# A change to a kernel

A Trainium2 kernel in raw Bass for eight cores. Each change is traced through the code before it is run; then its result is given, and at the end why.

## The inputs

From the reference program:

~~~python
D_MODEL = 1024
BATCH = 8
SEQ = 4096
DEPTH = 1
ATT_HEAD_DIM = 128
ATT_GROUPS = ((128, 1), (512, 4), (2048, 16))
ATT_N_GROUPS = 3
ATT_KV_HEADS = 4
ATT_Q_HEADS = ATT_N_GROUPS * ATT_KV_HEADS
ATT_Q_WIDTH = ATT_Q_HEADS * ATT_HEAD_DIM
ATT_KV_WIDTH = ATT_KV_HEADS * ATT_HEAD_DIM
ATT_BLOCK = 128
ROPE_THETA = 10000.0
M_HEADS = 4
M_HEAD_DIM = 256
M_WIDTH = M_HEADS * M_HEAD_DIM
M_CONV = 4
M_CHUNK = 128
IN_WIDTH = ATT_Q_WIDTH + 3 * ATT_KV_WIDTH + 3 * M_WIDTH + 2 * D_MODEL
LN_EPS = 1e-5
def setup_inputs(seed: int = 0) -> dict:
    key = jax.random.key(seed)
    ks = jax.random.split(key, 24)
    f32 = jnp.float32
    beta = (8.0 * DEPTH) ** -0.25
    def nrm(k, shape, scale):
        return jax.random.normal(k, shape, f32) * scale
    x = jax.random.normal(ks[0], (BATCH, SEQ, D_MODEL), f32)
    c = jax.random.normal(ks[1], (BATCH, D_MODEL), f32)
    offset = jax.random.randint(ks[2], (BATCH, 1), 0, 1024, dtype=jnp.int32)
    positions = (jnp.arange(SEQ, dtype=jnp.int32)[None, :] + offset).astype(jnp.int32)
    w_ada = nrm(ks[3], (DEPTH, D_MODEL, 3 * D_MODEL), D_MODEL ** -0.5)
    b_ada = nrm(ks[4], (DEPTH, 3 * D_MODEL), 0.02)
    w_in = nrm(ks[5], (DEPTH, D_MODEL, IN_WIDTH), D_MODEL ** -0.5)
    conv_w = nrm(ks[6], (DEPTH, M_CONV, M_WIDTH), M_CONV ** -0.5)
    conv_b = nrm(ks[7], (DEPTH, M_WIDTH), 0.02)
    w_qm = nrm(ks[8], (DEPTH, M_HEADS, M_HEAD_DIM, M_HEAD_DIM), M_HEAD_DIM ** -0.5)
    w_km = nrm(ks[9], (DEPTH, M_HEADS, M_HEAD_DIM, M_HEAD_DIM), M_HEAD_DIM ** -0.5)
    w_vm = nrm(ks[10], (DEPTH, M_HEADS, M_HEAD_DIM, M_HEAD_DIM), M_HEAD_DIM ** -0.5)
    w_if = nrm(ks[11], (DEPTH, 3 * M_WIDTH, 2 * M_HEADS), (3 * M_WIDTH) ** -0.5)
    b_i = nrm(ks[12], (DEPTH, M_HEADS), 0.1)
    b_f = 3.0 + nrm(ks[13], (DEPTH, M_HEADS), 0.5)
    b_if = jnp.concatenate([b_i, b_f], axis=-1)
    mh_norm_w = 1.0 + nrm(ks[14], (DEPTH, M_WIDTH), 0.02)
    skip_m = 1.0 + nrm(ks[15], (DEPTH, M_WIDTH), 0.02)
    w_pa = nrm(ks[16], (DEPTH, ATT_KV_WIDTH, D_MODEL), beta * ATT_KV_WIDTH ** -0.5)
    w_pm = nrm(ks[17], (DEPTH, M_WIDTH, D_MODEL), beta * M_WIDTH ** -0.5)
    w_out = nrm(ks[18], (DEPTH, D_MODEL, D_MODEL), beta * D_MODEL ** -0.5)
    ln_g = 1.0 + nrm(ks[19], (DEPTH, D_MODEL), 0.02)
    ln_b = nrm(ks[20], (DEPTH, D_MODEL), 0.02)
    return {'x': x, 'c': c, 'positions': positions, 'w_ada': w_ada, 'b_ada': b_ada,
            'w_in': w_in, 'conv_w': conv_w, 'conv_b': conv_b, 'w_qm': w_qm, 'w_km': w_km,
            'w_vm': w_vm, 'w_if': w_if, 'b_if': b_if, 'mh_norm_w': mh_norm_w, 'skip_m': skip_m,
            'w_pa': w_pa, 'w_pm': w_pm, 'w_out': w_out, 'ln_g': ln_g, 'ln_b': ln_b}
~~~

## The kernel

This version passes the check below. Parts that the changes do not touch are left out, as marked.

~~~python
import numpy as np
from contextlib import ExitStack
import concourse.bass as bass
import concourse.mybir as mybir
from concourse.bass_utils import run_bass_kernel_spmd
F32 = mybir.dt.float32
BF16 = mybir.dt.bfloat16
I32 = mybir.dt.int32
AF = mybir.ActivationFunctionType
ALU = mybir.AluOpType
AX = mybir.AxisListType
P = 128
D = 1024
BLK = 512
S_LEN = 4096
NBLK = S_LEN // BLK
NTILE = S_LEN // P
HALF = S_LEN // 2
# ... lines 19 to 29 left out
CK_XM0, CK_XM1, CK_ZM0, CK_ZM1, CK_ZA, CK_OM0, CK_OM1, \
    CK_GA0, CK_GA1, CK_GM0, CK_GM1, CK_PA, CK_PM0, CK_PM1, CK_OUT0, CK_OUT1 = range(16)
NCHUNK = 16
W_IN_COL = (6, 7, 8, 9, 5, 10, 11, 12, 13, 14, 15)
# ... lines 34 to 48 left out
        return [], [("GATE", q - 10)]
    return [("XM", 0, q - 2)] if q > 1 else [], []
def rope_due(n):
    return n - 2 if n > 33 or n < 32 and n % 16 > 1 else None
def chunk_fill(a, t):
# ... lines 54 to 60 stand in the diff
        for part in stage0_keys(a):
            names += part
    for st in range(NSTAGE):
        for q in range(12):
            for part in slot_keys(st, q):
                names += part
    order = [(key, "D" if key[0] in ("QK", "GATE") else "A") for key in names]
    for a in range(NBLK):
        if a:
# ... lines 70 to 77 stand in the diff
            order += [(key, "D" if key[0] == "OUT" else "A") for key in keys if key is not None]
        order += [(("PA", a, j), "D") for j in range(8)]
        if a + 1 < NBLK:
            order += [(("XM", a + 1, j), "A") for j in range(8)]
    order += [(("PM", NBLK - 1, j), "D") for j in range(8)]
    order += [(("OUT", NBLK - 1, c, t), "D") for c in range(2) for t in range(4)]
    pos, emptier, count = {}, [], []
    n = {"A": 0, "D": 0}
    for i, (key, eng) in enumerate(order):
# ... lines 87 to 92 left out
LAST_OF_CHUNK = {
    CK_ZA: lambda a: ("ZA", a, 3),
    CK_XM0: lambda a: ("XM", a, 3), CK_XM1: lambda a: ("XM", a, 7), CK_ZM0: lambda a: ("ZM", a, 3),
    CK_ZM1: lambda a: ("ZM", a, 7), CK_OM0: lambda a: ("OM", a, 0, 3), CK_OM1: lambda a: ("OM", a, 1, 3),
    CK_GA0: lambda a: ("GA", a, 3), CK_GA1: lambda a: ("GA", a, 7), CK_GM0: lambda a: ("GM", a, 3),
    CK_GM1: lambda a: ("GM", a, 7), CK_PA: lambda a: ("PA", a, 7), CK_PM0: lambda a: ("PM", a, 3),
    CK_PM1: lambda a: ("PM", a, 7), CK_OUT0: lambda a: ("OUT", a, 0, 3), CK_OUT1: lambda a: ("OUT", a, 1, 3),
}
def weight_order():
    seq = [(0, CK_XM0), (0, CK_XM1)]
    for a in range(NBLK):
        if a:
# ... lines 105 to 112 stand in the diff
W_SEQ = weight_order()
W_POS = {key: i for i, key in enumerate(W_SEQ)}
def w_buf(i):
    return i % 2
def att_tile(g, st, q, jj):
    h, half = divmod(st, 2)
    krow = 4 if h % 2 == 0 else 0
    grp, j4 = divmod(q, 4)
    kt, kt0 = g.QK[half][:, krow, :], g.QK[0][:, krow, :]
    if grp == 0:
        t = 4 * j4 + jj
        own, first, back = slice(t * P, (t + 1) * P), t == 0, slice(15 * P, 16 * P)
        both = slice((t - 1) * P, (t + 1) * P)
        vi, vprev = t, 15
    elif grp == 1:
        own, first, back = slice(j4 * BLK + jj, (j4 + 1) * BLK, 4), j4 == 0, slice(3 * BLK + jj, HALF, 4)
        both = slice((j4 - 1) * BLK + jj, (j4 + 1) * BLK, 4)
        vi, vprev = 16 + 4 * j4 + jj, 16 + 12 + jj
    else:
        c = 4 * j4 + jj
        own, first, back = slice(c, HALF, 16), True, slice(c, HALF, 16)
        both = None
        vi, vprev = 32 + c, 32 + c
    queries = g.QK[half][:, 1 + grp, own]
    v_own = g.Vr[st % 3][:, vi, :]
    if not first:
        step = 4 if grp == 1 else 1
        return queries, kt[:, own], v_own, kt[:, both], None, g.Vr[st % 3][:, vi - step, :]
    if half:
        return queries, kt[:, own], v_own, None, kt0[:, back], g.Vr[(st - 1) % 3][:, vprev, :]
    return queries, kt[:, own], v_own, None, None, None
def lacks_before(st, q, jj):
    grp, j4 = divmod(q, 4)
    return st % 2 == 0 and (grp == 2 or (grp == 1 and j4 == 0) or (grp == 0 and j4 == 0 and jj == 0))
class Names:
    pass
def build_nc():
# ... lines 150 to 152 left out
    def din(name, shape, dt=F32):
        return nc.dram_tensor(name, list(shape), dt, kind="ExternalInput").ap()
# ... lines 155 to 184 left out
    g.vd = nc.dram_tensor("vd", [4, S_LEN, 128], BF16).ap()
    g.hd = nc.dram_tensor("hd", [NBLK, P, 8, BLK], BF16).ap()
# ... lines 187 to 199 left out
    g.ident_b = sb("ident_b", [P, 128], BF16)
# ... lines 201 to 229 left out
    g.QK = [sb("QK%d" % i, [P, 5, HALF], BF16) for i in range(2)]
    after_QK = place["at"]
    v_at = place["at"]
    g.Vr = [sb("Vr%d" % i, [P, 48, 128], BF16) for i in range(3)]
# ... lines 234 to 245 left out
    qk_bytes = 5 * HALF * 2
# ... lines 247 to 251 left out
    g.vst = [g.QK[i][:, 0, :].rearrange("p (r c) -> p r c", r=4) for i in range(2)]
# ... lines 253 to 279 left out
    g.hT = sb("hT", [P, 8, BLK], BF16)
# ... lines 281 to 286 left out
    gmT = sb("gmT", [P, 8, BLK], BF16)
# ... lines 288 to 293 left out
    g.og = g.zs
    g.ogT = sb("ogT", [P, 4, BLK], BF16)
    g.yminT = sb("yminT", [P, 8, BLK], BF16)
# ... lines 297 to 300 left out
    g.xcT = sb("xcT", [P, 8, BLK], BF16)
    g.zmT = sb("zmT", [P, 8, BLK], BF16)
    g.om = sb("om", [P, 4, D], BF16)
    g.qkmT = [sb("qmT", [P, 8, BLK], BF16), sb("kmT", [P, 8, BLK], BF16)]
# ... lines 305 to 321 left out
    g.gT = [sb("gaT", [P, 8, BLK], BF16), gmT]
    g.mT = sb("mT", [P, 8, BLK], BF16)
    g.xr = [sb("xr%d" % i, [P, D], F32) for i in range(4)]
# ... lines 325 to 328 left out
    with ExitStack() as st:
        def sem(name):
            return st.enter_context(nc.semaphore(name))
        g.b012 = st.enter_context(nc.psum_tensor("b012", [P, 1536], F32))
        g.b3 = st.enter_context(nc.psum_tensor("b3", [P, 512], F32))
        g.pj = [st.enter_context(nc.psum_tensor("pj%d" % i, [P, 512], F32)) for i in range(2)]
        g.tA = st.enter_context(nc.psum_tensor("tA", [P, 1024], BF16))
        g.tB = st.enter_context(nc.psum_tensor("tB", [P, 1024], BF16))
        s.const = [sem("d_const%d" % i) for i in range(14)]
# ... lines 338 to 342 left out
        s.wst = [sem("d_wst%d" % i) for i in range(2)]
        s.wqk = [sem("d_wqk%d" % i) for i in range(4)]
        s.wv = sem("d_wv")
        s.xt = [sem("d_xt%d" % i) for i in range(XT_RING)]
# ... lines 347 to 352 stand in the diff
        s.xr = [sem("d_xr%d" % i) for i in range(4)]
        s.y = [sem("d_y%d" % i) for i in range(4)]
        s.ada = sem("pe_ada")
        s.gsl = sem("pe_gate_slice")
# ... lines 357 to 361 left out
        s.pv = sem("pe_pv")
        s.ogt = sem("pe_ogt")
# ... lines 364 to 372 left out
        s.apj = sem("act_pj")
# ... lines 374 to 378 left out
        s.ogc = sem("act_ogc")
# ... lines 380 to 392 left out
        s.sma = sem("dve_masked")
# ... lines 394 to 399 left out
        s.dh = sem("dve_h")
# ... lines 401 to 403 left out
        s.dfin = sem("dve_final")
# ... lines 405 to 430 left out
def tensor_program(e, g, s):
    def room(key):
        i = POS[key] - 2
        if i >= 0:
            e.wait_ge(s.apj if EMPTIER[i] == "A" else s.dpj, COUNT[i])
        return ring_bank(g, key)
    def weights(a, ck):
        i = W_POS[(a, ck)]
        e.wait_ge(s.wst[w_buf(i)], 16 * (i // 2 + 1))
        return g.wst[w_buf(i)]
    def project(key, w, c0, lhs_tokens=None):
        ps = room(key)
        for k in range(8):
            if lhs_tokens is None:
                m = e.matmul(ps, w[:, k, c0:c0 + 128], g.hT[:, k, :], start=k == 0, stop=k == 7)
            else:
                m = e.matmul(ps, g.hT[:, k, lhs_tokens], w[:, k, :], start=k == 0, stop=k == 7)
        m.then_inc(s.pj)
# ... lines 449 to 456 left out
    def v_tile(a, r):
        if r == 0:
            e.wait_ge(s.apj, COUNT[POS[("X", a, 7)]])
# ... lines 460 to 462 left out
        for k in range(8):
            m = e.matmul(ps, g.hT_all[:, k, a * BLK + r:(a + 1) * BLK:4], g.wst[1][:, k, :], start=k == 0, stop=k == 7)
        m.then_inc(s.pj)
    def rope_transposes(n):
# ... lines 467 to 469 left out
        for i in range(4):
            m = e.transpose(g.tB[:, n % 2 * 512 + i * 128:n % 2 * 512 + (i + 1) * 128],
                            g.qr[n % 3][:, i * 128:(i + 1) * 128], g.ident_b[:])
        m.then_inc(s.tq)
    def qk_tile(n):
        h, t = divmod(n, 32)
# ... lines 476 to 498 left out
    def fold(mi):
# ... lines 500 to 503 left out
        for j in range(8):
            h, dc = divmod(j, 2)
# ... lines 506 to 510 left out
    def fill(keys):
        for key in keys:
            if key[0] == "X":
                x_tile(key[1], key[2])
            elif key[0] == "V":
                v_tile(key[1], key[2])
            elif key[0] == "QK":
                qk_tile(key[1])
            elif key[0] == "GATE":
                gate_tile(key[1])
            else:
                if key[2] == 0:
                    e.wait_ge(s.hT, 16)
                project(key, weights(0, CK_XM0 + key[2] // 4), key[2] % 4 * 128)
    e.wait_ge(s.asilu, 1)
    for k in range(8):
# ... lines 527 to 531 left out
        m.then_inc(s.ada)
# ... lines 533 to 535 left out
    m.then_inc(s.ada)
# ... lines 537 to 548 left out
    m.then_inc(s.ada)
    rope_transposes(14)
    rope_transposes(15)
    def scores(G):
        st, q = divmod(G, 12)
# ... lines 554 to 557 left out
        for jj in range(4):
            pr = 2 * G + jj // 2
            if jj % 2 == 0 and pr > 2:
                e.wait_ge(s.sma, 2 * (pr - 2))
# ... lines 562 to 571 left out
    def p_transposes(G):
        st, q = divmod(G, 12)
        e.wait_ge(s.ex, 4 * G + 4)
        e.wait_ge(s.pc, G)
        for jj in range(4):
            for part in range(2):
                if part == 0 and lacks_before(st, q, jj):
                    continue
                m = e.transpose(g.tA[:, (4 * part + jj) * 128:(4 * part + jj + 1) * 128],
                                g.Pb[G % 2][:, jj, part * 128:(part + 1) * 128], g.ident_b[:])
        m.then_inc(s.tp)
# ... lines 583 to 589 stand in the diff
            _, _, v_own, _, _, v_before = att_tile(g, st, q, jj)
            out = g.b3[:, jj * 128:(jj + 1) * 128]
            if v_before is not None:
                e.matmul(out, g.PT[G % 2][:, jj, :], v_before, start=True, stop=False)
            m = e.matmul(out, g.PT[G % 2][:, 4 + jj, :], v_own, start=v_before is None, stop=True)
        m.then_inc(s.pv)
    scores(0)
    for G in range(NQUAD):
# ... lines 598 to 609 stand in the diff
            rope_transposes(30)
            rope_transposes(31)
    values(NQUAD - 1)
    e.wait_ge(s.oe, NQUAD)
    def chunk_tiles(name, ck, a, first):
        w = weights(a, ck)
        for jj in range(4):
            project((name, a, first + jj), w, jj * 128)
    def pm_tiles(a):
        e.wait_ge(s.em, 16 * (a + 1))
        for c in range(2):
            w = weights(a, CK_PM0 + c)
# ... lines 622 to 626 left out
    def out_half(key, part):
# ... lines 628 to 630 left out
        w = weights(a, CK_OUT0 + c)
# ... lines 632 to 636 left out
    def gate_half(key, part):
        name, a, j = key
        w = weights(a, (CK_GA0 if name == "GA" else CK_GM0) + j // 4)
# ... lines 640 to 644 left out
    def fill_half(key, part):
        if key is None:
            return
        if key[0] == "OUT":
# ... lines 649 to 651 left out
    def qkm_tiles(a, lo, hi):
        for i in range(lo, hi):
            h, ec, m_ = i // 4, i // 2 % 2, i % 2
            ps = room(("QKM", a, i))
            wb = g.wk_b if m_ else g.wq_b
# ... lines 657 to 662 stand in the diff
        else:
            e.wait_ge(s.cst, 32 * a)
        for c in range(4):
            for j in range(8):
# ... lines 667 to 678 left out
    def chunk_inputs(a, t):
# ... lines 680 to 699 left out
        if t == 0:
            e.wait_ge(s.apj, COUNT[POS[("QKM", a, 15)]])
# ... lines 702 to 708 left out
    def state(a, t, h):
        ci = 4 * a + t
        tb = t % 2
        if h == 0:
            e.wait_ge(s.apj, COUNT[POS[("KM", a, t, 1)]])
# ... lines 714 to 723 left out
    def sums(a, t, h):
# ... lines 725 to 730 left out
        if n > 1:
            e.wait_ge(s.dh, 4 * (n - 1))
# ... lines 733 to 737 left out
    def chunk_steps(a, t):
        f = chunk_fill(a, t)
        for h in range(4):
            fill_half(f[2 + h // 2], h % 2)
            state(a, t, h)
# ... lines 743 to 759 stand in the diff
        for j in range(8):
            ps = room(("PA", a, j))
            for k in range(4):
                m = e.matmul(ps, w[:, k, j * 128:(j + 1) * 128], g.ogT[:, k, :], start=k == 0, stop=k == 3)
            m.then_inc(s.pj)
    def hidden_transposes(a, p):
# ... lines 766 to 769 left out
        for jj in range(2):
            for t in range(4):
                j = 2 * p + jj
                m = e.transpose(g.tA[:, jj * 512 + t * 128:jj * 512 + (t + 1) * 128],
                                g.hn[:, t, j * 128:(j + 1) * 128], g.ident_b[:])
        m.then_inc(s.ht)
    def xm_tiles(a, lo, hi):
        if lo == 0:
            e.wait_ge(s.hT, 16 * (a + 1))
        for j in range(lo, hi):
            project(("XM", a, j), weights(a, CK_XM0 + j // 4), j % 4 * 128)
    for i in range(3):
        e.wait_ge(s.wsmall[i], 16)
    for a in range(NBLK):
        if a:
            pm_tiles(a - 1)
        chunk_tiles("ZM", CK_ZM0, a, 0)
        chunk_tiles("ZM", CK_ZM1, a, 4)
# ... lines 788 to 799 stand in the diff
                e.wait_ge(s.dg, 17 * a + 2)
                e.transpose(g.b3[0:16, 128:256], g.gv4[:], g.ident_f).then_inc(s.gt)
            if i == 5:
                e.wait_ge(s.dg, 17 * a + 4)
                e.matmul(g.b3[:, 64:80], g.ones_f[0:16, :], g.mx16[0:16, 16:32], start=True, stop=True).then_inc(s.gt)
# ... lines 805 to 812 stand in the diff
            if a + 1 < NBLK:
                xm_tiles(a + 1, 2 * p, 2 * p + 2)
    pm_tiles(NBLK - 1)
    for c in range(2):
        for t in range(4):
            for part in range(2):
                out_half(("OUT", NBLK - 1, c, t), part)
def scalar_program(e, g, s):
    def full(key):
        e.wait_ge(s.pj, POS[key] + 1)
        return ring_bank(g, key)
# ... lines 824 to 830 left out
    def qk_copy(n):
        h, t = divmod(n, 32)
# ... lines 833 to 835 left out
        if n == 32:
            for i in range(4):
                e.wait_ge(s.vst[i], 16 * NBLK)
        e.wait_ge(s.tq, n + 1)
        e.copy(g.QK[t // 16][:, row:row + 4, t % 16 * P:(t % 16 + 1) * P],
               g.tB[:, n % 2 * 512:n % 2 * 512 + 512].rearrange("p (r j) -> p r j", r=4)).then_inc(s.cq)
    def xm_copy(a, j):
        if a and j == 0:
            e.wait_ge(s.halo_out, 8 * a)
        e.copy(g.xmT[:, j, 3:515], full(("XM", a, j))).then_inc(s.apj)
    def fill(keys):
        for key in keys:
            if key[0] == "X":
# ... lines 849 to 851 left out
                e.activation(g.hT_all[:, k, a * BLK:(a + 1) * BLK], full(key), AF.Identity,
                             bias=g.sh[:, k:k + 1], scale=g.sc1[:, k:k + 1]).then_inc(s.apj)
            elif key[0] == "V":
                _, a, r = key
                if r == 0 and a > 1:
                    for h in range(4):
                        e.wait_ge(s.vst[h], 16 * (a - 1))
                e.copy(g.vst[a % 2][:, r, :], full(key)).then_inc(s.apj)
            elif key[0] == "QK":
                if rope_due(key[1]) is not None:
                    qk_copy(rope_due(key[1]))
            elif key[0] == "XM":
                xm_copy(0, key[2])
        if keys and keys[-1][0] == "V" and keys[-1][2] == 3 and keys[-1][1] + 1 < NBLK:
            x_norm(keys[-1][1] + 1)
    e.wait_ge(s.const[3], 16)
    e.activation(g.siluc[:], g.cTs[:], AF.Silu).then_inc(s.asilu)
    for c in range(4):
        for i, dst in enumerate((g.sinT, g.cosT)):
            e.wait_ge(s.dang, 12 * c + 6 * (i + 1))
            e.activation(dst[:, 8 * c:8 * c + 8, :], g.angQ[:], AF.Sin).then_inc(s.trig)
    e.wait_ge(s.pset, 3)
    x_norm(0)
    for a in range(4):
        for part in stage0_keys(a):
            fill(part)
    qk_copy(14)
# ... lines 879 to 888 stand in the diff
    def p_copy(G):
        st, q = divmod(G, 12)
        lo = sum(lacks_before(st, q, jj) for jj in range(4))
        e.wait_ge(s.tp, G + 1)
        if G > 1:
            e.wait_ge(s.pv, G - 1)
        e.copy(g.PT[G % 2][:, lo:8, :], g.tA[:, lo * 128:1024].rearrange("p (t j) -> p t j", j=128)).then_inc(s.pc)
    def o_copy(G):
        e.wait_ge(s.pv, G + 1)
        e.copy(g.Ot[G % 4][:, :, 0:128], g.b3[:].rearrange("p (t j) -> p t j", j=128)).then_inc(s.oe)
# ... lines 899 to 912 stand in the diff
            qk_copy(30)
            qk_copy(31)
    o_copy(NQUAD - 1)
    def conv_silu(a, j):
        if a and j == 0:
            e.wait_ge(s.ae, 8 * a)
        e.wait_ge(s.cv, 32 * a + 4 * j + 4)
        e.activation(g.xcT[:, j, :], g.cacc[j % 2][:], AF.Silu, bias=g.convb[:, j:j + 1]).then_inc(s.axc)
    def zm_silu(a, j):
        if a and j == 0:
            e.wait_ge(s.em, 16 * a)
        e.activation(g.zmT[:, j, :], full(("ZM", a, j)), AF.Silu).then_inc(s.apj)
    def qkm_copy(a, i):
        if a and i == 0:
            e.wait_ge(s.num, 16 * a)
        h, ec, m_ = i // 4, i // 2 % 2, i % 2
        ps = full(("QKM", a, i))
        if m_ == 0:
# ... lines 931 to 936 stand in the diff
        name, a, j = key
        if a and j == 0:
            last = ("PA" if name == "GA" else "PM", a - 1, 7)
            e.wait_ge(s.dpj, COUNT[POS[last]])
        e.activation(g.gT[0 if name == "GA" else 1][:, j, :], full(key), AF.Sigmoid).then_inc(s.apj)
    def chunk_inputs(a, t):
# ... lines 943 to 949 left out
        for hp in range(2):
            ps = full(("VM", a, t, hp))
# ... lines 952 to 955 left out
            m.then_inc(s.apj)
            fill_out(f[hp])
        for hp in range(2):
            e.mul(g.kt[tb][:, hp * 512:(hp + 1) * 512], full(("KM", a, t, hp)), 1.0 / 16.0).then_inc(s.apj)
# ... lines 960 to 980 left out
            e.wait_ge(s.axc, 8 * (a + 1))
        if j > 1:
            e.wait_ge(s.em, 16 * a + 2 * (j - 2) + 1)
        e.activation(g.cacc[j % 2][:], g.xcT[:, j, :], AF.Identity, scale=g.skipc[:, j:j + 1]).then_inc(s.ae)
# ... lines 985 to 998 stand in the diff
        e.wait_ge(s.ga, 3 * a + 1)
# ... lines 1000 to 1012 stand in the diff
        for t in range(4):
            f = chunk_fill(a, t)
            chunk_inputs(a, t)
            state_scaled(a, t, 0)
            state_scaled(a, t, 1)
            fill_out(f[2])
            state_scaled(a, t, 2)
            state_scaled(a, t, 3)
            fill_out(f[3])
            if t:
# ... lines 1023 to 1037 stand in the diff
        for p in range(4):
            if a + 1 < NBLK:
                xm_copy(a + 1, 2 * p)
                xm_copy(a + 1, 2 * p + 1)
            if p < 3:
                skip_term(a, 2 * p + 2)
                skip_term(a, 2 * p + 3)
def vector_program(e, g, s):
    def full(key):
        e.wait_ge(s.pj, POS[key] + 1)
        return ring_bank(g, key)
# ... lines 1049 to 1061 left out
    def rope(n):
        t = n % 32
        ps = full(("QK", n))
# ... lines 1065 to 1073 left out
        e.tensor_tensor(t2v[:, :, 1, :], psv[:, :, 0, :], sb1, ALU.mult).then_inc(s.dpj)
        if n > 2:
            e.wait_ge(s.tq, n - 2)
        e.wait_ge(s.rp, 2 * n + 2)
        e.wait_ge(s.dpj, COUNT[POS[("QK", n)]])
        e.tensor_tensor(g.qr[n % 3][:], g.t1[:], g.t2[:], ALU.add).then_inc(s.rq)
    def gate_row(i):
        ps = full(("GATE", i))
        e.tensor_tensor(g.gate_bc[:, i * 512:(i + 1) * 512], ps, g.gate_bc[:, i * 512:(i + 1) * 512],
                        ALU.add).then_inc(s.dpj)
    def fill(keys):
        for key in keys:
            if key[0] == "QK":
                rope(key[1])
            elif key[0] == "GATE":
                gate_row(key[1])
        if keys and keys[-1][0] == "V" and keys[-1][2] == 3 and keys[-1][1] + 1 < NBLK:
            x_stats(keys[-1][1] + 1)
    e.wait_ge(s.const[0], 16)
    e.tensor_copy(g.ident_b[:], g.ident_f).then_inc(s.dset)
    e.tensor_copy(g.triU_b[:], g.tri_f).then_inc(s.dset)
    e.wait_ge(s.const[2], 16)
    e.tensor_copy(g.pos_f[:], g.pos_i[:]).then_inc(s.dset)
    e.wait_ge(s.const[1], 16)
    e.wait_ge(s.dset, 3)
    for c in range(4):
# ... lines 1100 to 1103 left out
        for i in range(2):
            src = g.angT if i == 0 else g.angT2
# ... lines 1106 to 1111 left out
            e.tensor_scalar(g.angQ[:], src[:], INV2PI, None, ALU.mult).then_inc(s.dang)
# ... lines 1113 to 1117 left out
            e.scalar_tensor_tensor(g.angQ[:], g.angQ[:], -TWO_PI, src[:], ALU.mult, ALU.add).then_inc(s.dang)
# ... lines 1119 to 1121 left out
    e.wait_ge(s.ada, 8)
    for piece in range(4):
        src = g.b012[0:1, piece * 512:(piece + 1) * 512] if piece < 3 else g.b3[0:1, :]
        e.tensor_copy(g.adarow[0:1, piece * 512:(piece + 1) * 512], src).then_inc(s.arow)
    e.wait_ge(s.const[4], 16)
    e.wait_ge(s.ada, 9)
# ... lines 1128 to 1142 left out
    e.wait_ge(s.ada, 10)
# ... lines 1144 to 1151 left out
    def masked(G):
        st, q = divmod(G, 12)
# ... lines 1154 to 1157 left out
        for jj in range(4):
# ... lines 1159 to 1163 left out
            e.tensor_tensor_reduce(g.sm[G % 2][:, jj, lo:256], g.b012[:, c0 + lo:c0 + 256], g.mask[:, lo:256],
                                   -(128.0 ** -0.5), 3.0e38, ALU.add, ALU.min,
                                   g.Ot[G % 4][:, jj, 128:129]).then_inc(s.sma)
    e.wait_ge(s.const[13], 16)
# ... lines 1168 to 1170 left out
    for G in range(NQUAD):
        before, after = slot_keys(G // 12, G % 12)
        if G + 1 < NQUAD:
            masked(G + 1)
        fill(before)
        fill(after)
        if G == 84:
            e.wait_ge(s.pv, 72)
            for k in range(8):
                e.tensor_scalar(g.sbc[:, k, :], g.ones_f, g.gatec[:, k:k + 1], None, ALU.mult).then_inc(s.dset2)
            e.wait_ge(s.const[12], 16)
    def conv(a, j):
        ca = g.cacc[j % 2]
        n = 32 * a + 4 * j
        if j == 0:
            e.wait_ge(s.halo_in, a + 1)
            if a == 0:
                e.wait_ge(s.const[7], 16)
            else:
                e.wait_ge(s.em, 16 * a)
        e.wait_ge(s.apj, COUNT[POS[("XM", a, j)]])
# ... lines 1192 to 1198 left out
    def pm_out(a, j):
        ps = full(("PM", a, j))
# ... lines 1201 to 1207 left out
    def out_rows(key):
        _, a, c, t = key
        i = 4 * c + t
        ps = full(("OUT", a, c, t))
        if i < 2:
            e.wait_ge(s.mt, 8 * (a + 1))
        else:
            e.wait_ge(s.dfin, 28 * a + i - 1)
# ... lines 1216 to 1218 left out
        e.wait_ge(s.xr[t], 16 * (a + 1))
        e.wait_ge(s.dpj, COUNT[POS[("OUT", a, c, t)]])
        xh = g.xr[t][:, c * 512:(c + 1) * 512]
        e.scalar_tensor_tensor(xh, xh, ALPHA, g.u1[i % 2][:], ALU.mult, ALU.add).then_inc(s.dfin)
    def out_stats(a):
        n = 28 * a
        e.wait_ge(s.dfin, n + 8)
        if a:
            e.wait_ge(s.prs3, 2 * a)
        for t in range(4):
            for hf in range(2):
                e.bn_stats(g.bn3[:, t, hf, :], g.xr[t][:, hf * 512:(hf + 1) * 512]).then_inc(s.dfin)
            e.wait_ge(s.dfin, n + 8 + 3 * t + 2)
            e.bn_aggr(g.mv3[:, t, :], g.bn3[:, t].rearrange("p a b -> p (a b)")).then_inc(s.dfin)
    def out_final(a, t):
        n = 28 * a + 20 + 2 * t
        if t == 0:
            e.wait_ge(s.prs3, 2 * (a + 1))
            if a == 0:
                e.wait_ge(s.const[10], 16)
                e.wait_ge(s.const[11], 16)
        e.wait_ge(s.dfin, n)
        e.scalar_tensor_tensor(g.xr[t][:], g.xr[t][:], g.mv3[:, t, 0:1], g.lng_bc[:], ALU.subtract,
                               ALU.mult).then_inc(s.dfin)
        e.wait_ge(s.dfin, n + 1)
        e.scalar_tensor_tensor(g.xr[t][:], g.xr[t][:], g.rs3[:, t:t + 1], g.lnb_bc[:], ALU.mult,
                               ALU.add).then_inc(s.dfin)
# ... lines 1246 to 1273 left out
    def hidden(a, t, h):
# ... lines 1275 to 1277 left out
        if h == 0:
            if t == 0:
                e.wait_ge(s.apj, COUNT[POS[("OM", a, 1, 3)]])
            if ci > 1:
                e.wait_ge(s.ah, 4 * (ci - 1))
            if ci:
                e.wait_ge(s.dh, 16 * ci)
# ... lines 1285 to 1287 left out
        e.tensor_scalar(dc[:, 4 + h:5 + h], ps[:, 256:257], -1.0, None, ALU.mult).then_inc(s.dh)
        e.wait_ge(s.dh, n + 1)
        e.scalar_tensor_tensor(dc[:, h:h + 1], ps[:, 256:257], dc[:, 4 + h:5 + h],
                               g.gx4[:, 32 + 4 * t + h:33 + 4 * t + h], ALU.max, ALU.max).then_inc(s.dh)
        e.wait_ge(s.dh, n + 2)
        e.reciprocal(dc[:, 8 + h:9 + h], dc[:, h:h + 1]).then_inc(s.dh)
        e.wait_ge(s.dh, n + 3)
        e.scalar_tensor_tensor(g.hg[tb][:, h * 256:(h + 1) * 256], ps[:, 0:256], dc[:, 8 + h:9 + h],
                               g.om[:, t, h * 256:(h + 1) * 256], ALU.mult, ALU.mult).then_inc(s.dh)
    def hidden_stats(a, t):
# ... lines 1298 to 1304 left out
        for h in range(4):
            e.wait_ge(s.dh, 4 * (4 * ci + h + 1))
# ... lines 1307 to 1310 left out
    def fill_out(key):
        if key is not None and key[0] == "OUT":
            out_rows(key)
    def hidden_out(a, j):
# ... lines 1315 to 1320 left out
        elif a:
            e.wait_ge(s.dfin, 28 * a - 20)
        e.scalar_tensor_tensor(g.u1[j % 2][:], g.tA[:, j % 2 * 512:(j % 2 + 1) * 512], g.mhw[:, j:j + 1],
# ... lines 1324 to 1326 left out
    for a in range(NBLK):
# ... lines 1328 to 1333 left out
        if a:
            e.wait_ge(s.dh, 64 * a)
# ... lines 1336 to 1398 left out
        e.wait_ge(s.apj, COUNT[POS[("ZA", a, 3)]])
        if a:
            e.wait_ge(s.ogt, 2 * a)
        e.tensor_tensor(g.og[:].rearrange("p r (h d) -> p h r d", h=4),
                        g.MO[:, 0:16, 0:128].rearrange("p (h r) d -> p h r d", h=4),
                        g.zs[:].rearrange("p r (h d) -> p h r d", h=4), ALU.mult).then_inc(s.fin)
        for t in range(4):
# ... lines 1406 to 1409 left out
            score_mask(a, t)
            state(a, t, 0)
            state(a, t, 1)
            fill_out(f[2])
# ... lines 1414 to 1419 stand in the diff
            hidden(a, t, 2)
            hidden(a, t, 3)
            fill_out(f[5])
# ... lines 1423 to 1436 stand in the diff
    for j in range(8):
        pm_out(a, j)
    for c in range(2):
        for t in range(4):
            out_rows(("OUT", a, c, t))
    out_stats(a)
    for t in range(4):
        out_final(a, t)
def gpsimd_program(e, g, s):
# ... lines 1446 to 1449 left out
    e.dma_start(out=g.mask[:], in_=g.mg12_d[:, 0:256]).then_inc(s.const[13], 16)
# ... lines 1451 to 1459 left out
    def cast(ck):
        if ck <= CK_GM1:
            src, k = g.w_in[:, W_IN_COL[ck] * 512:(W_IN_COL[ck] + 1) * 512], 8
        elif ck == CK_PA:
            src, k = g.w_pa, 4
        elif ck in (CK_PM0, CK_PM1):
            c = ck - CK_PM0
            src, k = g.w_pm[:, c * 512:(c + 1) * 512], 8
        else:
            c = ck - CK_OUT0
# ... lines 1470 to 1480 stand in the diff
        if G in (15, 20, 25, 30):
            e.wait_ge(s.pv, G)
            if G == 15:
                e.wait_ge(s.pj, POS[("QK", 31)] + 1)
            head_weights(2, [G // 5 - 3])
        if G in (40, 45, 50, 55):
            e.wait_ge(s.pv, G)
# ... lines 1488 to 1491 left out
    for i, (dst, src) in enumerate(((g.wq_b, g.w_qm), (g.wk_b, g.w_km), (g.wv_b, g.w_vm))):
        e.dma_start(out=dst[:], in_=src.rearrange("h (c p) e -> p h c e", p=P)).then_inc(s.wsmall[i], 16)
# ... lines 1494 to 1497 left out
    def halo(a):
# ... lines 1499 to 1503 left out
        for j in range(8):
            e.wait_ge(s.apj, COUNT[POS[("XM", a, j)]])
            e.tensor_copy(g.halo[:, j, 0:3], g.xmT[:, j, 512:515]).then_inc(s.halo_out)
    def out_rstd(a):
        e.wait_ge(s.dfin, 28 * a + 20)
# ... lines 1509 to 1531 left out
    for a in range(NBLK):
# ... lines 1533 to 1536 left out
        if a + 1 < NBLK:
            halo(a + 1)
    out_rstd(NBLK - 1)
def sync_program(e, g, s):
# ... lines 1541 to 1543 left out
    late = [(g.lng_bc[:], g.ln_g[0:1, :].partition_broadcast(P)),
            (g.lnb_bc[:], g.ln_b[0:1, :].partition_broadcast(P)),
            (g.gate_bc[:], g.b_ada[0:1, 2 * D:3 * D].partition_broadcast(P))]
    def ada_slice(k):
        if k > 3:
            e.wait_ge(s.ada, k - 3)
# ... lines 1550 to 1561 left out
    def rows(a, t):
        return slice(a * BLK + t * P, a * BLK + (t + 1) * P)
# ... lines 1564 to 1567 left out
    def h_store(a):
        e.wait_ge(s.apj, COUNT[POS[("X", a, 7)]])
        e.dma_start(out=g.hd[a], in_=g.hT_all[:, :, a * BLK:(a + 1) * BLK]).then_inc(s.hst[a], 16)
    def v_store(a):
        e.wait_ge(s.apj, COUNT[POS[("V", a, 3)]])
        for h in range(4):
            e.dma_start(out=g.vd[h, a * BLK:(a + 1) * BLK, :].rearrange("(i r) d -> i r d", r=4),
                        in_=g.vst[a % 2][:, :, h * 128:(h + 1) * 128]).then_inc(s.vst[h], 16)
    def v_load(st, grp):
        h, half = divmod(st, 2)
        src = g.vd[h, half * HALF:(half + 1) * HALF, :]
# ... lines 1579 to 1586 stand in the diff
                        in_=src.rearrange("(n i r) d -> i n (r d)", n=4, r=4)).then_inc(s.vl[1], 16)
        else:
            e.dma_start(out=dst[:, 32:48, :].rearrange("p c d -> p (c d)"),
                        in_=src.rearrange("(i c) d -> i (c d)", c=16)).then_inc(s.vl[2], 16)
    def load_weights(i):
        a, ck = W_SEQ[i]
        if a == 0:
            e.wait_ge(s.cast[ck], 16)
        if i > 1:
            b, before = W_SEQ[i - 2]
            e.wait_ge(s.pj, POS[LAST_OF_CHUNK[before](b)] + 1)
        e.dma_start(out=g.wst[w_buf(i)][:].rearrange("p k n -> p (k n)"), in_=g.wbf[ck]).then_inc(s.wst[w_buf(i)], 16)
# ... lines 1599 to 1603 left out
    def o_store(G):
        st, q = divmod(G, 12)
        h, half = divmod(st, 2)
        grp, j4 = divmod(q, 4)
        e.wait_ge(s.oe, G + 1)
        src = g.Ot[G % 4][:]
        out = g.od[grp, h, half * HALF:(half + 1) * HALF, :]
        if grp == 0:
            out = out[j4 * BLK:(j4 + 1) * BLK, :].rearrange("(t p) c -> p t c", p=P)
        elif grp == 1:
            out = out[j4 * BLK:(j4 + 1) * BLK, :].rearrange("(i r) c -> i r c", r=4)
        else:
            out = out.rearrange("(i c) e -> i c e", c=16)[:, 4 * j4:4 * j4 + 4, :]
        e.dma_start(out=out, in_=src).then_inc(s.od[G % 4], 16)
    for i, (dst, src) in enumerate(consts[:5]):
        e.dma_start(out=dst, in_=src).then_inc(s.const[i], 16)
# ... lines 1620 to 1629 left out
    e.wait_ge(s.ada, 8)
    e.dma_start(out=g.wif_s[:], in_=g.w_if.rearrange("(c p) g -> p c g", p=P)).then_inc(s.wifT[0], 16)
    for i, (dst, src) in enumerate(consts[5:]):
        e.dma_start(out=dst, in_=src).then_inc(s.const[5 + i], 16)
# ... lines 1634 to 1642 left out
    for grp in range(3):
        v_load(0, grp)
    for G in range(NQUAD):
        st, q = divmod(G, 12)
        if st == 0:
# ... lines 1648 to 1650 left out
                    x_load(T)
                h_store(a)
            if q % 3 == 1:
                v_store(a)
            if q == 11:
# ... lines 1656 to 1670 stand in the diff
            e.wait_ge(s.dpj, COUNT[POS[("PM", a - 1, 7)]])
        for i in range(3):
# ... lines 1673 to 1703 stand in the diff
    i = np.arange(128)[:, None]
    p = np.arange(128)[None, :]
    mg0 = np.zeros((128, 4, 5, 128), np.float32)
    for r in range(4):
# ... lines 1708 to 1723 left out
    invf = np.broadcast_to(invf[None, :], (128, 64)).copy()
# ... lines 1725 to 1768 left out
~~~

## The check

Each version is built for the chip and then run in the instruction-level simulator with its race detector on. The run must end, and the outputs must be finite and agree with the reference within bounds. A version can fail by a data race, a semaphore race, a deadlock, NaN or inf, wrong values, a read of memory that it has not written, or a refusal by the build. The simulator fills memory that was never written with NaN and refuses most reads of bytes that still belong to an earlier tile.

## Change 1, to the kernel above

~~~diff
--- before.py
+++ after.py
@@ -54,7 +54,8 @@
     gates = [("GA", a, j) for j in range(8)] + [("GM", a, j) for j in range(8)]
     if a == 0:
         return [None, None] + gates[4 * t:4 * t + 4]
-    return ([("OUT", a - 1, c, r) for c in range(2) for r in range(4)] + gates)[6 * t:6 * t + 6]
+    rows = [("OUT", a - 1, c, r) for c in range(2) for r in range(4)]
+    return (rows[:4] + gates[:4] + rows[4:] + gates[4:])[6 * t:6 * t + 6]
 def ring_table():
     names = []
     for a in range(4):
@@ -70,8 +71,11 @@
             order += [(("PM", a - 1, j), "D") for j in range(8)]
         order += [(("ZM", a, j), "A") for j in range(8)]
         order += [(("ZA", a, r), "A") for r in range(4)]
+        order += [(("OM", a, 0, t), "A") for t in range(2)]
         for i in range(8):
-            order += [(("QKM", a, 2 * i), "A"), (("QKM", a, 2 * i + 1), "A"), (("OM", a, i // 4, i % 4), "A")]
+            order += [(("QKM", a, 2 * i), "A"), (("QKM", a, 2 * i + 1), "A")]
+            if i < 6:
+                order += [(("OM", a, (i + 2) // 4, (i + 2) % 4), "A")]
         for t in range(4):
             f = chunk_fill(a, t)
             keys = [("VM", a, t, 0), f[0], ("VM", a, t, 1), f[1], ("KM", a, t, 0), ("KM", a, t, 1)] + f[2:]
@@ -105,8 +109,10 @@
             seq += [(a - 1, CK_PM0), (a - 1, CK_PM1)]
         seq += [(a, ck) for ck in (CK_ZM0, CK_ZM1, CK_ZA, CK_OM0, CK_OM1)]
         if a:
-            seq += [(a - 1, CK_OUT0), (a - 1, CK_OUT1)]
-        seq += [(a, ck) for ck in (CK_GA0, CK_GA1, CK_GM0, CK_GM1, CK_PA)]
+            seq += [(a - 1, CK_OUT0), (a, CK_GA0), (a - 1, CK_OUT1)]
+        else:
+            seq += [(a, CK_GA0)]
+        seq += [(a, ck) for ck in (CK_GA1, CK_GM0, CK_GM1, CK_PA)]
         if a + 1 < NBLK:
             seq += [(a + 1, CK_XM0), (a + 1, CK_XM1)]
     return seq + [(NBLK - 1, ck) for ck in (CK_PM0, CK_PM1, CK_OUT0, CK_OUT1)]
@@ -347,6 +353,7 @@
         s.hst = [sem("d_h_store%d" % i) for i in range(NBLK)]
         s.vst = [sem("d_v_store%d" % i) for i in range(4)]
         s.vl = [sem("d_v_load%d" % i) for i in range(3)]
+        s.vlp = [sem("d_v_load_pool%d" % i) for i in range(3)]
         s.od = [sem("d_o_store%d" % i) for i in range(4)]
         s.mo = [sem("d_o_load%d" % i) for i in range(3)]
         s.hT = sem("d_hT")
@@ -583,7 +590,10 @@
     def values(G):
         st, q = divmod(G, 12)
         if q % 4 == 0:
-            e.wait_ge(s.vl[q // 4], 16 * (st + 1))
+            if st < 2:
+                e.wait_ge(s.vl[q // 4], 16 * (st + 1))
+            else:
+                e.wait_ge(s.vlp[q // 4], 16 * (st - 1))
         e.wait_ge(s.pc, G + 1)
         e.wait_ge(s.oe, G)
         for jj in range(4):
@@ -598,12 +608,12 @@
         before, after = slot_keys(G // 12, G % 12)
         if G + 1 < NQUAD:
             scores(G + 1)
-        if G:
-            values(G - 1)
         if G == 84:
             rope_transposes(126)
             rope_transposes(127)
         fill(before)
+        if G:
+            values(G - 1)
         p_transposes(G)
         fill(after)
         if G == 10:
@@ -657,6 +667,8 @@
             for dc in range(2):
                 m = e.matmul(ps, wb[:, h, dc, ec * 128:(ec + 1) * 128], g.xcT[:, 2 * h + dc, :], start=dc == 0, stop=dc == 1)
             m.then_inc(s.pj)
+    def om_tile(a, i):
+        project(("OM", a, i // 4, i % 4), weights(a, CK_OM0 + i // 4), 0, slice(i % 4 * P, (i % 4 + 1) * P))
     def gate_sums(a):
         if a == 0:
             e.wait_ge(s.dset2, 4)
@@ -743,17 +755,16 @@
         for h in range(4):
             fill_half(f[4 + h // 2], h % 2)
             sums(a, t, h)
-    def og_transposes(a):
+    def og_transposes(a, half):
         e.wait_ge(s.fin, 14 * (a + 1))
         if a:
             e.wait_ge(s.em, 16 * a)
-        for half in range(2):
-            if half:
-                e.wait_ge(s.ogc, 2 * a + 1)
-            for i in range(8):
-                m = e.transpose(g.tA[:, i * 128:(i + 1) * 128],
-                                g.og[:, 2 * half + i // 4, i % 4 * 128:(i % 4 + 1) * 128], g.ident_b[:])
-            m.then_inc(s.ogt)
+        if half:
+            e.wait_ge(s.ogc, 2 * a + 1)
+        for i in range(8):
+            m = e.transpose(g.tA[:, i * 128:(i + 1) * 128],
+                            g.og[:, 2 * half + i // 4, i % 4 * 128:(i % 4 + 1) * 128], g.ident_b[:])
+        m.then_inc(s.ogt)
     def pa_tiles(a):
         w = weights(a, CK_PA)[:].rearrange("p k n -> p (k n)").rearrange("p (k n) -> p k n", k=4)
         e.wait_ge(s.ogc, 2 * (a + 1))
@@ -788,12 +799,14 @@
         w = weights(a, CK_ZA)
         for r in range(4):
             project(("ZA", a, r), w, 0, slice(r, BLK, 4))
+        om_tile(a, 0)
+        om_tile(a, 1)
         e.wait_ge(s.axc, 8 * (a + 1))
         gate_sums(a)
         for i in range(8):
             qkm_tiles(a, 2 * i, 2 * i + 2)
-            w = weights(a, CK_OM0 + i // 4)
-            project(("OM", a, i // 4, i % 4), w, 0, slice(i % 4 * P, (i % 4 + 1) * P))
+            if i < 6:
+                om_tile(a, i + 2)
             if i == 1:
                 gate_prefix(a)
             if i == 3:
@@ -805,8 +818,8 @@
         for t in range(4):
             chunk_inputs(a, t)
             chunk_steps(a, t)
-            if t == 1:
-                og_transposes(a)
+            if t in (1, 2):
+                og_transposes(a, t - 1)
         pa_tiles(a)
         for p in range(4):
             hidden_transposes(a, p)
@@ -879,10 +892,10 @@
     qk_copy(15)
     def exp(G):
         st, q = divmod(G, 12)
-        e.wait_ge(s.sma, 4 * G + 4)
         if G > 1:
             e.wait_ge(s.tp, G - 1)
         for jj in range(4):
+            e.wait_ge(s.sma, 4 * G + jj + 1)
             lo = 128 if lacks_before(st, q, jj) else 0
             e.activation(g.Pb[G % 2][:, jj, lo:256], g.sm[G % 2][:, jj, lo:256], AF.Exp, scale=-1.0,
                          bias=g.Ot[G % 4][:, jj, 128:129], accum_out=g.Ot[G % 4][:, jj, 129:130]).then_inc(s.ex)
@@ -899,14 +912,14 @@
     exp(0)
     for G in range(NQUAD):
         before, after = slot_keys(G // 12, G % 12)
-        if G:
-            o_copy(G - 1)
         if G + 1 < NQUAD:
             exp(G + 1)
         if G == 84:
             qk_copy(126)
             qk_copy(127)
         fill(before)
+        if G:
+            o_copy(G - 1)
         p_copy(G)
         fill(after)
         if G == 10:
@@ -931,6 +944,9 @@
             e.copy(g.qkmT[0][:, 2 * h + ec, :], ps).then_inc(s.apj)
         else:
             e.mul(g.qkmT[1][:, 2 * h + ec, :], ps, 1.0 / 16.0).then_inc(s.apj)
+    def om_sigmoid(a, i):
+        c, t = divmod(i, 4)
+        e.activation(g.om[:, t, c * 512:(c + 1) * 512], full(("OM", a, c, t)), AF.Sigmoid).then_inc(s.apj)
     def fill_out(key):
         if key is None or key[0] == "OUT":
             return
@@ -985,14 +1001,19 @@
     for a in range(NBLK):
         for j in range(8):
             zm_silu(a, j)
-            if j in (0, 1, 3, 4, 6, 7):
-                conv_silu(a, (0, 1, 0, 2, 3, 0, 4, 5)[j])
+            if j in (1, 2, 4, 5, 7):
+                conv_silu(a, (0, 0, 1, 0, 2, 3, 0, 4)[j])
         if a:
             e.wait_ge(s.ogt, 2 * a)
         for r in range(4):
             e.activation(g.zs[:, r, :], full(("ZA", a, r)), AF.Silu).then_inc(s.apj)
-            if r % 2:
-                conv_silu(a, 6 + r // 2)
+            if r in (0, 2):
+                conv_silu(a, 5 + r // 2)
+        conv_silu(a, 7)
+        if a:
+            e.wait_ge(s.dh, 64 * a)
+        om_sigmoid(a, 0)
+        om_sigmoid(a, 1)
         g4 = g.gsb4[:].rearrange("p (c g) -> p c g", g=8)
         e.wait_ge(s.dg, 17 * a + 1)
         e.activation(g.ge4[:].rearrange("p (c h) -> p c h", h=4), g4[:, :, 4:8], AF.Exp, scale=-1.0).then_inc(s.ga)
@@ -1000,13 +1021,11 @@
         e.activation(g.gn4[:], g.ge4[:], AF.Ln, bias=g.one_col).then_inc(s.ga)
         e.wait_ge(s.fin, 14 * a + 3)
         e.activation(g.mgE[:], g.mgE[:], AF.Exp).then_inc(s.mge)
-        if a:
-            e.wait_ge(s.dh, 64 * a)
         for i in range(8):
             qkm_copy(a, 2 * i)
             qkm_copy(a, 2 * i + 1)
-            e.activation(g.om[:, i % 4, i // 4 * 512:(i // 4 + 1) * 512], full(("OM", a, i // 4, i % 4)),
-                         AF.Sigmoid).then_inc(s.apj)
+            if i < 6:
+                om_sigmoid(a, i + 2)
         e.wait_ge(s.dg, 17 * a + 17)
         e.activation(g.gx4[:], g.gx4[:], AF.Exp).then_inc(s.ga)
         e.wait_ge(s.ga, 3 * a + 3)
@@ -1023,15 +1042,15 @@
                 hidden_norm(a, t - 1)
             fill_out(f[4])
             fill_out(f[5])
-            if t == 1:
-                if a:
+            if t in (1, 2):
+                half = t - 1
+                if a and half == 0:
                     e.wait_ge(s.pj, POS[("PA", a - 1, 7)] + 1)
-                for half in range(2):
-                    e.wait_ge(s.ogt, 2 * a + half + 1)
-                    for r in range(2):
-                        m = e.copy(g.ogT[:, :, 2 * half + r:BLK:4],
-                                   g.tA[:, r * 512:(r + 1) * 512].rearrange("p (h j) -> p h j", h=4))
-                    m.then_inc(s.ogc)
+                e.wait_ge(s.ogt, 2 * a + half + 1)
+                for r in range(2):
+                    m = e.copy(g.ogT[:, :, 2 * half + r:BLK:4],
+                               g.tA[:, r * 512:(r + 1) * 512].rearrange("p (h j) -> p h j", h=4))
+                m.then_inc(s.ogc)
         skip_term(a, 0)
         skip_term(a, 1)
         hidden_norm(a, 3)
@@ -1414,6 +1433,8 @@
             state(a, t, 2)
             state(a, t, 3)
             fill_out(f[3])
+            if a and t == 3:
+                out_final(a - 1, 2)
             hidden(a, t, 0)
             hidden(a, t, 1)
             fill_out(f[4])
@@ -1423,14 +1444,16 @@
             hidden_stats(a, t)
             if a and t == 1:
                 out_stats(a - 1)
-            if a and t > 1:
-                out_final(a - 1, 2 * t - 4)
-                out_final(a - 1, 2 * t - 3)
+            if a and t == 2:
+                out_final(a - 1, 0)
+                out_final(a - 1, 1)
         for j in range(8):
             ps = full(("PA", a, j))
             if j == 0:
                 e.wait_ge(s.apj, COUNT[POS[("GA", a, 7)]])
             e.tensor_tensor(g.mT[:, j, :], ps, g.gT[0][:, j, :], ALU.mult).then_inc(s.dpj)
+        if a:
+            out_final(a - 1, 3)
         for j in range(8):
             hidden_out(a, j)
     a = NBLK - 1
@@ -1470,11 +1493,29 @@
             src, k = g.w_out[:, c * 512:(c + 1) * 512], 8
         e.dma_start(out=g.wbf[ck].rearrange("p (k n) -> p k n", k=k),
                     in_=src.rearrange("(k p) n -> p k n", p=P)).then_inc(s.cast[ck], 16)
+    e.wait_ge(s.ada, 5)
     e.dma_start(out=g.wst[1][:], in_=g.w_in[:, 2048:2560].rearrange("(k p) n -> p k n", p=P)).then_inc(s.wv, 16)
     head_weights(0, range(4))
     e.wait_ge(s.pj, POS[("V", 7, 3)] + 1)
     head_weights(1, range(4))
+    def v_load(st, grp):
+        h, half = divmod(st, 2)
+        src = g.vd[h, half * HALF:(half + 1) * HALF, :]
+        dst = g.Vr[st % 3]
+        if grp == 0:
+            e.dma_start(out=dst[:, 0:16, :], in_=src.rearrange("(t p) d -> p t d", p=P)).then_inc(s.vlp[0], 16)
+        elif grp == 1:
+            e.dma_start(out=dst[:, 16:32, :].rearrange("p (n r) d -> p n (r d)", n=4),
+                        in_=src.rearrange("(n i r) d -> i n (r d)", n=4, r=4)).then_inc(s.vlp[1], 16)
+        else:
+            e.dma_start(out=dst[:, 32:48, :].rearrange("p c d -> p (c d)"),
+                        in_=src.rearrange("(i c) d -> i (c d)", c=16)).then_inc(s.vlp[2], 16)
+    for h in range(4):
+        e.wait_ge(s.vst[h], 16 * NBLK)
     for G in range(12, 88):
+        if G < 84 and G % 12 in (1, 4, 7):
+            e.wait_ge(s.pv, G)
+            v_load(G // 12 + 1, G % 12 // 3)
         if G % 5 == 2:
             e.wait_ge(s.pv, G)
             cast(G // 5 - 2)
@@ -1579,8 +1620,6 @@
         dst = g.Vr[st % 3]
         if grp == 0:
             e.wait_ge(s.vst[h], 16 * (4 if st == 0 else 8))
-            if st > 1:
-                e.wait_ge(s.pv, 12 * (st - 1))
             e.dma_start(out=dst[:, 0:16, :], in_=src.rearrange("(t p) d -> p t d", p=P)).then_inc(s.vl[0], 16)
         elif grp == 1:
             e.dma_start(out=dst[:, 16:32, :].rearrange("p (n r) d -> p n (r d)", n=4),
@@ -1656,15 +1695,19 @@
                 e.wait_ge(s.pj, POS[("X", 7, 7)] + 1)
                 for grp in range(3):
                     v_load(1, grp)
-        elif st < 7 and q in (1, 4, 7):
-            v_load(st + 1, q // 3)
         if G == 84:
             e.wait_ge(s.pj, POS[("QK", 127)] + 1)
             h_load(0)
             load_weights(0)
+        if G == 86:
             load_weights(1)
-            for i, (dst, src) in enumerate(late):
-                e.dma_start(out=dst, in_=src).then_inc(s.const[10 + i], 16)
+        if 87 <= G < 90:
+            dst, src = late[89 - G]
+            e.dma_start(out=dst, in_=src).then_inc(s.const[99 - G], 16)
+        if G == 93:
+            load_weights(2)
+        if G == 95:
+            load_weights(3)
         o_store(G)
     def o_load(a):
         if a:
@@ -1673,31 +1716,40 @@
             e.dma_start(out=g.MO[:, 16 * i:16 * i + 16, :].rearrange("p (h r) e -> p h (r e)", h=4),
                         in_=g.od[i, :, a * BLK:(a + 1) * BLK, :].rearrange("h (i r) e -> i h (r e)", r=4)
                         ).then_inc(s.mo[i], 16)
-    def x_load_again(a):
-        for t in range(4):
-            if a:
-                e.wait_ge(s.y[t], 16 * a)
-            e.dma_start(out=g.xr[t][:], in_=g.x[rows(a, t), :]).then_inc(s.xr[t], 16)
-    def y_store(a):
-        for t in range(4):
-            e.wait_ge(s.dfin, 28 * a + 20 + 2 * t + 2)
-            e.dma_start(out=g.y[rows(a, t), :], in_=g.xr[t][:]).then_inc(s.y[t], 16)
+    def x_load_again(a, t):
+        if a:
+            e.wait_ge(s.y[t], 16 * a)
+        e.dma_start(out=g.xr[t][:], in_=g.x[rows(a, t), :]).then_inc(s.xr[t], 16)
+    def y_store(a, t):
+        e.wait_ge(s.dfin, 28 * a + 20 + 2 * t + 2)
+        e.dma_start(out=g.y[rows(a, t), :], in_=g.xr[t][:]).then_inc(s.y[t], 16)
     for i in range(4):
         e.wait_ge(s.od[i], 16 * (NQUAD // 4))
     for i, (a, ck) in enumerate(W_SEQ):
-        if i > 1:
+        if i > 3:
             load_weights(i)
-        if i == 1 or ck == CK_ZM1 and a:
+        if i == 1 or ck == CK_ZA and a:
             o_load(a)
         if ck == CK_PA and a + 1 < NBLK:
             h_load(a + 1)
-        if ck == CK_XM1 and a > 1:
-            y_store(a - 2)
-        if ck == CK_PM1:
-            if a == NBLK - 1:
-                y_store(a - 1)
-            x_load_again(a)
-    y_store(NBLK - 1)
+        if ck == CK_PA and a:
+            y_store(a - 1, 0)
+        if ck in (CK_XM0, CK_XM1) and a > 1:
+            y_store(a - 2, 1 if ck == CK_XM0 else 2)
+        if ck == CK_PM0 and a:
+            y_store(a - 1, 3)
+        if ck == CK_ZM1 and a:
+            x_load_again(a - 1, 0)
+        if ck == CK_OM0 and a:
+            x_load_again(a - 1, 1)
+        if ck == CK_OM1 and a:
+            x_load_again(a - 1, 2)
+            x_load_again(a - 1, 3)
+        if ck == CK_PM1 and a == NBLK - 1:
+            for t in range(4):
+                x_load_again(a, t)
+    for t in range(4):
+        y_store(NBLK - 1, t)
     for t in range(4):
         e.wait_ge(s.y[t], 16 * NBLK)
 def _consts():
~~~

### Trace

1. Hunks in diff order.
 - `chunk_fill`, `ring_table`, `weight_order`: order of OUT/GA and OM tiles in the pj ring, and of weight chunks in `wst[0..1]`.
 - `s.vlp`: three new semaphores; `values` waits on `s.vl` for st < 2, else on `s.vlp`.
 - PE and ACT loops: `values(G - 1)` and `o_copy(G - 1)` move behind `fill(before)` (bank b3, `Ot`, `PT`).
 - `om_tile`, `om_sigmoid`: OM tiles two places ahead. `og_transposes` is split over t = 1, 2 (`tA`, `ogT`, `s.ogt`, `s.ogc`).
 - `exp`: one `s.sma` wait per jj. Conv/ZM order on ACT. `out_final` spread on DVE.
 - Pool: `s.ada` wait, `v_load` for st 2 to 7 into `Vr[st % 3]`.
 - Sync: `load_weights(1)` moves to G = 86, the `late` constants to G = 87 to 89, weights 2 and 3 to G = 93 and 95; `x_load_again`, `y_store`, `o_load` are spread.

2. `v_load` on Pool. Loads are issued at `G % 12 in (1, 4, 7)` for G from 13 to 79, so for st 2 to 7, grp 0, 1, 2. Can st = 2 overwrite `Vr[2]` in use? No V rows have been loaded there before. For st = 3, at G = 25, `Vr[0]` last served st = 0 and, as `v_before`, st = 1, whose last quad is 23. The line `e.wait_ge(s.pv, G)` with G = 25 covers values(0..24). At st = 7, G = 73, `Vr[1]` was last read in st 5, up to quad 71, and pv 73 covers it. `vlp` reads 16 after the st = 2 load and 96 after st = 7; `16 * (st - 1)` gives 16 and 96. The `s.vst[h]` waits at 128 stand before the loop, so the DRAM rows of `vd` have landed. The counts agree.

3. The moved `values`. In iteration G the PE runs scores(G+1), fill, values(G-1), p_transposes(G); ACT runs exp(G+1), fill, o_copy(G-1), p_copy(G). values(G-1) needs `s.pc` at G, from p_copy(G-1) in ACT's previous iteration, and `s.oe` at G-1, from o_copy(G-2), also previous. o_copy(G-1) needs values(G-1), which stands before p_transposes(G), itself needed by the later p_copy(G). For G = 1, values(0) needs pc 1 and oe 0. No cycle arises from this pair alone.

4. `exp` per jj: `4 * G + jj + 1` counts exactly the masked pieces up to jj, as `masked` increments `s.sma` once per jj in order. The WAR on `Pb` is still covered by `e.wait_ge(s.tp, G - 1)`.

5. Weight loads 0 to 3. W_SEQ begins XM0, XM1, ZM0, ZM1. Load 2 at G = 93 waits for XM tile 3, computed in the last stage at q = 5 (G = 89); load 3 at G = 95 waits for XM tile 7, at q = 9 (G = 93). Load 1, needed by XM tile 4 at G = 90, is issued at G = 86. Each lies behind its readers and ahead of its users, provided the sync queue keeps moving.

6. The `late` constants. The new code is `dst, src = late[89 - G]` and `.then_inc(s.const[99 - G], 16)`. G = 87 gives `late[2]`, which is `gate_bc`, on const[12]; G = 88 gives `lnb_bc` on const[11]; G = 89 gives `lng_bc` on const[10]. The indices agree with the old `10 + i`. Who waits on const[12], and when? In the vector loop, under `if G == 84:`, stands `e.wait_ge(s.const[12], 16)`, after masked(85) and the fills of iteration 84. Does the sync queue reach its G = 87 without vector passing that line?

7. The machine around G = 84, with DVE held at const[12]:
 - DVE has issued masked up to 85, so `s.sma` stops at 4 * 86 = 344. masked(86) belongs to DVE iteration 85, behind the wait.
 - ACT iteration 84 runs exp(85) (sma 341 to 344), then o_copy(83), p_copy(84). Iteration 85 begins with exp(86), whose first `s.sma` wait is `4 * 86 + 1` = 345. ACT stops there, before o_copy(84). `s.oe` stays at 84.
 - PE may run scores(86), its fill and values(84), but these cannot raise `s.oe` or `s.sma`.
 - Sync at G = 84 issues `h_load(0)` and `load_weights(0)`, then `o_store(84)` with `e.wait_ge(s.oe, G + 1)`, that is 85. It stops there, three iterations before the const[12] DMA.
 
 Before the change the three `late` DMAs were issued in the G = 84 block, ahead of `o_store(84)`; only oe 84 was needed, from o_copy(83), which ACT reaches. Now DVE waits for sync, sync for ACT, ACT for DVE.

8. Could another increment open const[12]? Sixteen are needed. Const[13] is raised by Pool for the mask, and `consts[5:]` uses `s.const[5 + i]`; the length of `consts` is in left-out lines, but const[10] and [11] are waited on by `out_final` for `lng_bc` and `lnb_bc`, and const[12] guards `gate_bc` before `gate_row`, so `late` fills 10 to 12. The printed `gate_bc` load is the only one for that wait. Even the wait's position, before iteration 85, cannot be bypassed: the DVE queue is strict FIFO by the Trainium skill's page on TensorE, and a wait in its program holds what follows.

9. The remaining places, briefly. `og_transposes`: half 1 waits for ogc `2a + 1`, raised by ACT's copy in t = 1, and the PA wait uses `2 * (a + 1)`; counts hold. The `dfin` order is out_final 0, 1 at t = 2, then 2 at t = 3, then 3 after PA: indices `28a + 20 + 2t` stay in sequence. `om` is written after `e.wait_ge(s.dh, 64 * a)`, which moved ahead of the first `om_sigmoid`. `y_store(a - 1, 0)` at CK_PA of block a waits for a result made at t = 2. None of these is reached if step 7 holds.

10. Weighing: the cycle of step 7 does not depend on timing; every schedule meets it at quad 84 to 86, before any block of the second phase. No earlier printed access looked faulty. The forecast is a deadlock: DVE on const[12], ACT on sma 345, sync on oe 85.

Verdict before the run: it deadlocks (chance of passing: 3 in 100).

### Result

The version failed with a semaphore race.

~~~text
SemaphoreRace: PE (I-2531) waits for semaphore $172 d_v_load_pool1 >= 16, which can be met by Pool (I-26227) (incremented it to 16) and also by Pool (I-26245) (incremented it to 32): on hardware the wait may pass after either.
~~~

## Trying a fix

I-2531 is likely `values(28)` waiting for `vlp[1]` at 16; I-26227 and I-26245 are the Pool loads for st 2 and 3. The latter goes out at G = 28, where `s.pv` >= 28 covers only `values(27)`, so nothing orders its increment after that wait or the first load. Group 2 slips likewise: issued at G = 31, awaited in `values(32)`. The change brought these places to Pool. G % 12 in (1, 5, 9) supplies the order, since `pv` then covers each wait. Two further faults wait behind it. Step 7's cycle on const[12] is real; the wait belongs before `gate_row(0)`, the first reader. The spread `y_store` never stores block 6, t 1 and 2: `s.y[1]` stays at 96, while `x_load_again(7, 1)` needs 112.

~~~diff
--- before.py
+++ after.py
@@ -1098,4 +1098,6 @@
         e.tensor_tensor(g.qr[n % 3][:], g.t1[:], g.t2[:], ALU.add).then_inc(s.rq)
     def gate_row(i):
+        if i == 0:
+            e.wait_ge(s.const[12], 16)
         ps = full(("GATE", i))
         e.tensor_tensor(g.gate_bc[:, i * 512:(i + 1) * 512], ps, g.gate_bc[:, i * 512:(i + 1) * 512],
@@ -1198,5 +1200,4 @@
             for k in range(8):
                 e.tensor_scalar(g.sbc[:, k, :], g.ones_f, g.gatec[:, k:k + 1], None, ALU.mult).then_inc(s.dset2)
-            e.wait_ge(s.const[12], 16)
     def conv(a, j):
         ca = g.cacc[j % 2]
@@ -1514,7 +1515,7 @@
         e.wait_ge(s.vst[h], 16 * NBLK)
     for G in range(12, 88):
-        if G < 84 and G % 12 in (1, 4, 7):
+        if G < 84 and G % 12 in (1, 5, 9):
             e.wait_ge(s.pv, G)
-            v_load(G // 12 + 1, G % 12 // 3)
+            v_load(G // 12 + 1, G % 12 // 4)
         if G % 5 == 2:
             e.wait_ge(s.pv, G)
@@ -1747,4 +1748,6 @@
             x_load_again(a - 1, 3)
         if ck == CK_PM1 and a == NBLK - 1:
+            y_store(a - 1, 1)
+            y_store(a - 1, 2)
             for t in range(4):
                 x_load_again(a, t)
~~~

Each Pool load now follows the completed quad that held the previous wait of its group, and still precedes its first reader by a wide margin. Sync can reach G = 87 without DVE being held, and the gate rows come likely at G = 94 and 95. All four `s.y` counts reach 112 and then 128. The risk is a left-out use of `gate_bc`, or another race in the many moved lines that the first report hid. Chance of passing: 62 in 100.

The patched version passed the check.

The race on `vlp` is gone, and the run ends, so no deadlock is left; it does not test the three repairs separately. The patched version was not run on a chip. The patch cures the faults: `pv` at 29 and 33 proves the earlier waits passed. It gives up early issue: group 1 loads go out one quad later, group 2 two, and rows 1 and 2 of block 6 are stored at `CK_PM1`.

## Why change 1 failed

The deciding rule comes from the message: a wait must not be one that an uncounted increment can also meet. That increment has to be ordered after the wait, or after the increments that the wait counted. Group 0 already obeyed it: its stage 3 load goes out at G = 25, after `values(24)`. In the starting kernel the loads stood on sync, behind `o_store(G - 1)`, which waits for `oe` at G. That does not cover `values(G)` either, so the printed code does not show what protected groups 1 and 2.

A chip could go wrong too. By the Trainium skill's DMA page, early engine completions of a second DMA can fill the count while the first is still landing, so stale V rows are possible (not run).

The other two faults follow from the printed lines; no run reported them. A wait must not stand ahead of work that its own increment needs, and every count awaited must be issued: before the change, `y_store(a - 1)` under `a == NBLK - 1` stored block 6.

The trace in hindsight. Step 2 stopped too early at "The counts agree.", which holds for the totals. It checked totals and the reuse of `Vr`, and its two worked issue points, G = 25 and G = 73, are both group 0. It never asked whether the next increment on `vlp[1]` comes after the earlier wait; setting G = 28 beside `if q % 4 == 0` in `values` shows that it does not.

Step 7's cycle on const[12] holds by the code, but the race at quad 28 was what the check reported, so step 10's forecast of a deadlock failed. Its line "No earlier printed access looked faulty" passed over the printed load at G = 28. The patched version lacks the cycle: the wait stands in `gate_row`, likely first reached late in the last stage.

Step 9 looked at `y_store(a - 1, 0)` and not at the end of the sequence. W_SEQ has no `CK_XM0` or `CK_XM1` for a block 8, so `y_store(a - 2, ...)` under those keys ends at block 5.

To carry over. When loads that share one semaphore are gated by a consumer's progress count, check for each group that the gate for load k+1 proves that the consumer has passed its wait for load k, or that the increments which this wait counts have already landed, not merely that the totals match.
